# A change to a kernel

A Trainium2 kernel in raw Bass. Each change is traced through the code before it is run; then its result is given, and at the end why.

## The inputs

From the reference program:

~~~python
D_MODEL = 1024
BATCH = 1
SEQ = 1024
DEPTH = 1
CHUNK = 64
HEAD_DIM = 64
RWKV_WIDTH = D_MODEL // 2
RWKV_HEADS = RWKV_WIDTH // HEAD_DIM
ATTN_WIDTH = D_MODEL - RWKV_WIDTH
ATTN_HEADS = ATTN_WIDTH // HEAD_DIM
KV_HEADS = 2
GQA_GROUP = ATTN_HEADS // KV_HEADS
KV_WIDTH = KV_HEADS * HEAD_DIM
WINDOW = 128
WINDOW_CHUNKS = WINDOW // CHUNK
DECAY_LORA = 64
AAA_LORA = 64
GATE_LORA = 128
D_FF = -(-8 * D_MODEL // (3 * 256)) * 256
NORM_EPS = 1e-6
GN_EPS = 64e-5
L2_EPS = 1e-12
NEG_INF = -1e30
RWKV_IN_WIDTH = 3 * RWKV_WIDTH + DECAY_LORA + AAA_LORA + GATE_LORA
IN_WIDTH = RWKV_IN_WIDTH + ATTN_WIDTH + 2 * KV_WIDTH
kernel_name = "hybrid_rwkv7_swa_sink_alibi_block"
_drawn_inputs = setup_inputs
def setup_inputs(seed: int = 0) -> dict:
    key = jax.random.key(seed)
    ks = jax.random.split(key, 24)
    nrm = lambda k, shape, s: jax.random.normal(k, shape, jnp.float32) * s
    L = DEPTH
    return {
        "x": nrm(ks[0], (BATCH, SEQ, D_MODEL), 1.0),
        "norm_mix_g": 1.0 + nrm(ks[1], (L, D_MODEL), 0.02),
        "w_in": nrm(ks[2], (L, D_MODEL, IN_WIDTH), D_MODEL ** -0.5),
        "mu_shift": jax.random.uniform(ks[3], (L, RWKV_IN_WIDTH), jnp.float32),
        "w0": nrm(ks[4], (L, RWKV_WIDTH), 0.5),
        "w_up": nrm(ks[5], (L, DECAY_LORA, RWKV_WIDTH), DECAY_LORA ** -0.5),
        "a0": nrm(ks[6], (L, RWKV_WIDTH), 0.5),
        "a_up": nrm(ks[7], (L, AAA_LORA, RWKV_WIDTH), AAA_LORA ** -0.5),
        "g_up": nrm(ks[8], (L, GATE_LORA, RWKV_WIDTH), GATE_LORA ** -0.5),
        "k_k": 0.85 + nrm(ks[9], (L, RWKV_WIDTH), 0.05),
        "k_a": 1.0 + nrm(ks[10], (L, RWKV_WIDTH), 0.05),
        "r_k": nrm(ks[11], (L, RWKV_HEADS, HEAD_DIM), 0.1),
        "gn_g": 1.0 + nrm(ks[12], (L, RWKV_WIDTH), 0.02),
        "gn_b": nrm(ks[13], (L, RWKV_WIDTH), 0.02),
        "sinks": nrm(ks[14], (L, ATTN_HEADS), 1.0),
        "w_out": nrm(ks[15], (L, D_MODEL, D_MODEL), D_MODEL ** -0.5),
        "norm_ffn_g": 1.0 + nrm(ks[16], (L, D_MODEL), 0.02),
        "w_gate_up": nrm(ks[17], (L, D_MODEL, 2 * D_FF), D_MODEL ** -0.5),
        "w_down": nrm(ks[18], (L, D_FF, D_MODEL), D_FF ** -0.5),
        "norm_final_g": 1.0 + nrm(ks[19], (D_MODEL,), 0.02),
    }
def setup_inputs(seed=0):
    import zlib
    import numpy as np
    out = dict(_drawn_inputs(seed))
    spreads = {}
    factors = {'norm_mix_g': 3.053,
     'k_k': 36.311,
     'gn_g': 21.847,
     'gn_b': 21.98,
     'sinks': 25.272,
     'norm_ffn_g': 4.128,
     'norm_final_g': 8.056}
    for name, (base, spread) in spreads.items():
        noise = np.random.default_rng([zlib.crc32(name.encode()), seed]).standard_normal(out[name].shape)
        drawn = base * np.exp(spread * noise) if base else spread * noise
        out[name] = __import__('jax').numpy.asarray(drawn.astype(out[name].dtype))
    for name, factor in factors.items():
        out[name] = (out[name] * factor).astype(out[name].dtype)
    return out
~~~

## The kernel

This version passes the check below. Parts that the changes do not touch are left out, as marked.

~~~python
from contextlib import ExitStack
import numpy as np
import concourse.bass as bass
from concourse import mybir
ALU = mybir.AluOpType
ACT = mybir.ActivationFunctionType
AX_X = mybir.AxisListType.X
F32 = mybir.dt.float32
F32R = mybir.dt.float32r
U32 = mybir.dt.uint32
P = 128
T = 1024
D = 1024
NT = T // P
KD = D // P
HD = 64
H = 8
NP = H // 2
# ... lines 19 to 21 left out
NIN = NRW + NAT
FF = 2816
HALF = 512
# ... lines 25 to 27 left out
BAND = 192
DECAY = float(np.exp(-0.5))
# ... lines 30 to 32 left out
NEG = -1e30
LEVELS = [16, 32]
C_ID, C_CUM, C_UP, C_LID, C_LEV, C_BLK, C_ONE, C_PAIR, C_END = np.cumsum([0, P, P + 4, 2 * P, 2 * P, 2 * P, P, P, 4]).tolist()
R_MU, R_A0, R_KK, R_KA, R_RK, R_GG, R_GB, R_N1, R_N2, R_END = np.cumsum(
    [0, NRW, NP, NP, NP, NP, NP, NP, KD, KD]).tolist()
def constants():
    s, t = np.arange(P)[:, None], np.arange(P)[None, :]
    mid = P // 2
    c = np.zeros((P, C_END), np.float32)
    c[:, C_ID:C_ID + P] = s == t
    c[:, C_CUM:C_CUM + P + 1] = (s < np.arange(P + 1)[None, :]).astype(np.float32) - (s < mid)
# ... lines 44 to 52 left out
    c[:, C_PAIR:C_PAIR + 2] = s // HD == np.arange(2)[None, :]
    return c
def alibi():
    q, k = np.arange(P)[:, None], np.arange(BAND)[None, :] - HD
    seen = (k // HD <= q // HD) & (k // HD >= q // HD - 1)
# ... lines 58 to 64 stand in the diff
    root = ExitStack()
    def sem(name):
        return root.enter_context(nc.semaphore(name))
    BASE = (nc.sbuf_base + 31) // 32 * 32
    K = 1024
    def at(name, kb, shape, dt=F32):
        return nc.alloc_sbuf_tensor_at(name, shape, dt, offset=BASE + int(kb * K))
# ... lines 72 to 77 left out
    with root:
        bank = [root.enter_context(nc.psum_tensor(f"bank{b}", [P, HALF], F32)) for b in range(8)]
        full = [sem(f"bank_full{b}") for b in range(8)]
        free = [sem(f"bank_free{b}") for b in range(8)]
        class Jobs:
            base = [0] * 8
            def __init__(self, table, ahead=(), late=()):
                table = list(table) + list(ahead) + list(late)
                self.ahead, self.late = dict(ahead), dict(late)
                self.bank_of, self.nth, self.per = dict(table), {}, [0] * 8
                for job, b in table:
                    self.nth[job] = self.per[b]
                    self.per[b] += 1
                self.start = list(Jobs.base)
                for _, b in ahead:
                    self.start[b] += 1
            def end(self, tiles):
                self.last = tiles - 1
                for b in range(8):
                    Jobs.base[b] += self.per[b] * tiles
            def before(self, job, t):
                b = self.bank_of[job]
                n = self.start[b] + self.nth[job]
                if isinstance(t, int):
                    if t == -1 and job in self.ahead:
                        n += sum(other == b for other in self.late.values())
                    if t == self.last and job in self.late:
                        n -= sum(other == b for other in self.ahead.values())
                return t * self.per[b] + n
            def claim(self, pe, job, t):
                b = self.bank_of[job]
                pe.wait_ge(free[b], self.before(job, t))
                return bank[b]
            def done(self, mm, job):
                mm.then_inc(full[self.bank_of[job]], 1)
            def result(self, eng, job, t):
                b = self.bank_of[job]
                eng.wait_ge(full[b], self.before(job, t) + 1)
                return bank[b]
            def emptied(self, eng, job, t):
                eng.wait_ge(free[self.bank_of[job]], self.before(job, t) + 1)
            def read(self, ins, job):
                ins.then_inc(free[self.bank_of[job]], 1)
        class Order:
            def __init__(self, eng, name):
                self.eng, self.sem, self.n, self.turn, self.per = eng, sem(name), 0, 0, 0
            def __call__(self, ins):
                ins.then_inc(self.sem, 1)
                self.n += 1
                self.eng.wait_ge(self.sem, self.turn + self.n)
# ... lines 128 to 131 left out
                self.turn, self.n = t * per, self.origin
            def leave(self, tiles):
                assert self.n == self.origin + self.per
                self.n, self.turn, self.per = self.origin + self.per * tiles, 0, 0
# ... lines 136 to 142 stand in the diff
        ones = cst[:, C_ONE:C_ONE + P]
        arv = at("arv", 8, [P, 16, T])
        rkv, kkn = arv[:, 0:12, :], arv[:, 12:16, :]
        rT, kT, vT = rkv[:, 0:4, :], rkv[:, 4:8, :], rkv[:, 8:12, :]
        hhi, hlo = at("hhi", 56, [P, KD, T], F32R), at("hlo", 88, [P, KD, T], F32R)
        wg = at("wg", 120, [P, 2, T])
# ... lines 149 to 159 left out
        ab = at("ab", 72, [P, NP, T])
        sq = at("sq", 180.5, [P, T])
        sgo = at("sgo", 180.5, [P, 2, W])
        w_upz = at("w_upz", 184.5, [P, W])
# ... lines 164 to 170 stand in the diff
        st8 = at("st8", 148.5, [P, 10, H])
        snk = at("snk", 151.75, [P, H])
        mix = at("mix", 152, [P, 8, T])
        prod = at("prod", 184, [P, 2, HALF])
# ... lines 175 to 180 stand in the diff
        Ts1, Ts2 = at("Ts1", 104, [P, H, P]), at("Ts2", 108, [P, H, P])
        X, XT = at("X", 112, [P, H, P]), at("XT", 116, [P, H, P])
        ein, einv = at("ein", 120, [P, NP, P + 1]), at("einv", 123, [P, NP, P])
        bt, kt_, rs_, us_ = (at(n, kb, [P, W]) for n, kb in (("bt", 126), ("kt", 136), ("rs", 138), ("us", 140)))
        S, Sn = at("S", 142, [P, NP, P]), at("Sn", 144, [P, NP, P])
        oc, osq, on = at("oc", 146, [P, H, HD]), at("osq", 148, [P, H, HD]), at("on", 150, [P, H, HD])
        sgt, vtk = at("sgt", 188, [P, W]), at("vtk", 190, [P, W])
        sm = at("sm", 192, [P, 4, H])
# ... lines 189 to 191 left out
        LA, LV, LM, LY = (at(n, kb, [64, w]) for n, kb, w in (("LA", 203, 320), ("LV", 204.25, 320), ("LM", 205.5, 512),
# ... lines 193 to 201 left out
        rms2 = small[:, 48:56]
# ... lines 203 to 217 left out
        class Ring:
            def __init__(self, tag, kb):
# ... lines 220 to 223 left out
                self.landed = [sem(f"{tag}_landed{s}") for s in range(2)]
                self.hi_ready = sem(f"{tag}_hi")
                self.lo_ready = sem(f"{tag}_lo")
        class Layer:
# ... lines 228 to 235 left out
            def load(self, sp, s, turn, tile, rows=0, first=False):
                if not first:
                    sp.wait_ge(self.ring.lo_ready, 2 * turn + (2 * self.t0 + s - 1))
# ... lines 239 to 251 left out
            def split_lo(self, dve, s, turn):
                dve.wait_ge(self.ring.hi_ready, 2 * turn + (2 * self.t0 + s + 1))
                dve.tensor_tensor(self.ring.lo[:, s, 0:self.kt, :], self.ring.raw[:, s, 0:self.kt, :],
                                  self.ring.hi[:, s, 0:self.kt, :].bitcast(F32), ALU.subtract
                                  ).then_inc(self.ring.lo_ready, 1)
# ... lines 257 to 261 left out
            def half(self, pe, s, half, turn, ahi, alo, ready=None):
                pe.wait_ge(self.ring.lo_ready, 2 * turn + (2 * self.t0 + s + 1))
# ... lines 264 to 273 left out
            def some(self, pe, s, half, turn, ahi, alo, ks, low, high, ready):
                if low == 0:
                    pe.wait_ge(self.ring.lo_ready, 2 * turn + (2 * self.t0 + s + 1))
# ... lines 277 to 297 left out
        class Halves(Layer):
# ... lines 299 to 304 left out
            def products(self, pe, s, turn, ahi, alo, ready=None):
                pe.wait_ge(self.ring.lo_ready, 2 * turn + (2 * self.t0 + s + 1))
# ... lines 307 to 316 left out
        ring1, ring2 = Ring("ring1", RING1), Ring("ring2", RING2)
        def row(ap):
            return ap.rearrange("p a n -> p (a n)")
        s_cst, s_par = sem("s_cst"), sem("s_par")
        s_x = [sem(f"s_x{k}") for k in range(KD)]
        s_sqk, s_acc1, s_rms1, s_c0, s_dg, s_hh, s_hl = (
            sem(f"s1_{n}") for n in ("sqk", "acc", "rms", "c0", "dg", "hh", "hl"))
        s_w0h, s_w0l = sem("s1_w0h"), sem("s1_w0l")
# ... lines 325 to 328 left out
        IN = Layer(ring1, w_in, KD, NIN // 2 - 2, IN1)
        nsh = NRW // 2
        HEAD = 2
        def stage1_sync(sp):
            for k in range(KD):
                sp.dma_start(xin[:, k, :], x_t[:, k, :]).then_inc(s_x[k], 16)
                if k == 0:
                    sp.dma_start(par[:, :], par_in).then_inc(s_par, 16)
# ... lines 337 to 339 left out
        def stage1_scalar(act):
            def high(k):
                act.wait_ge(s_x[k], 16)
                act.activation(hhi[:, k, :], xin[:, k, :], ACT.Copy, scale=par[:, R_N1 + k:R_N1 + k + 1]).then_inc(s_hh, 1)
            def weights(s):
                act.wait_ge(ring1.landed[s], 16)
                act.activation(ring1.hi[:, s, 0:HEAD, :], ring1.raw[:, s, 0:HEAD, :], ACT.Copy).then_inc(s_w0h, 1)
            def rest(s):
                act.activation(ring1.hi[:, s, HEAD:KD, :], ring1.raw[:, s, HEAD:KD, :], ACT.Copy
                               ).then_inc(ring1.hi_ready, 1)
# ... lines 350 to 367 left out
            ins = act.activation(small[:, 8:16], b[:, 0:NT], ACT.Sqrt, bias=small[:, 32:33], scale=1.0 / D)
            JR.read(ins, "col")
        def stage1_tensor(pe):
# ... lines 371 to 381 left out
            for k in range(4):
                ready(k)
                for s in range(2):
                    if k == 0:
                        pe.wait_ge(s_w0l, s + 1)
                    if k == HEAD:
                        pe.wait_ge(ring1.lo_ready, s + 1)
# ... lines 389 to 410 left out
        def stage1_vector(dve):
            dve.memset(small[:, 32:33], EPS).then_inc(s_c0, 1)
            dve.wait_ge(s_par, 16)
            def low(k):
                dve.wait_ge(s_hh, k + 1)
                dve.scalar_tensor_tensor(hlo[:, k, :], xin[:, k, :], par[:, R_N1 + k:R_N1 + k + 1],
                                         hhi[:, k, :].bitcast(F32), ALU.mult, ALU.subtract).then_inc(s_hl, 1)
            def weights(s):
                dve.wait_ge(s_w0h, s + 1)
                dve.tensor_tensor(ring1.lo[:, s, 0:HEAD, :], ring1.raw[:, s, 0:HEAD, :],
                                  ring1.hi[:, s, 0:HEAD, :].bitcast(F32), ALU.subtract).then_inc(s_w0l, 1)
            def rest(s):
                dve.wait_ge(ring1.hi_ready, s + 1)
                dve.tensor_tensor(ring1.lo[:, s, HEAD:KD, :], ring1.raw[:, s, HEAD:KD, :],
                                  ring1.hi[:, s, HEAD:KD, :].bitcast(F32), ALU.subtract).then_inc(ring1.lo_ready, 1)
# ... lines 426 to 442 left out
            dve.reciprocal(small[:, 16:24], small[:, 8:16]).then_inc(s_rms1, 1)
            dve.wait_ge(s_rms1, 1)
            dve.wait_ge(s_cst, 16)
            for t in range(NT):
                dve.tensor_scalar(dg[:, t, :], ident, small[:, 16 + t:17 + t], None, ALU.mult).then_inc(s_dg, 1)
# ... lines 448 to 451 left out
        s_shift, s_att, s_z2, s_ks = sem("s_shift"), sem("s_att"), sem("s_z2"), sem("s_ks")
        s_wd, s_gd, s_ssp = sem("s_wd"), sem("s_gd"), sem("s_ssp")
        s_aup, s_wup, s_gup, s_sgo, s_vd = sem("s_aup"), sem("s_wup"), sem("s_gup"), sem("s_sgo"), sem("s_vd")
        s_sgd = [sem("s_sgd0"), sem("s_sgd1")]
        s_zd = sem("s_zd")
        s_rnx, s_tm, s_gm = sem("s4_rnx"), sem("s4_tm"), sem("s4_gm")
        s_sqr, s_nrm, s_root, s_rn, s_prod = (sem(f"s4_{n}") for n in ("sq", "nrm", "root", "rn", "prod"))
# ... lines 459 to 461 left out
        def stage2_sync(sp):
# ... lines 463 to 476 left out
            sp.dma_start(a_upz[HD:P, :], a_up[0]).then_inc(s_aup, 16)
            sp.wait_ge(s_shift, NRW + 1)
            sp.dma_start(w_upz[0:HD, :], w_up[0]).then_inc(s_wup, 16)
            sp.dma_start(w0b[:, :], w0.to_broadcast([P, W])).then_inc(s_wup, 16)
# ... lines 481 to 493 left out
        def stage2_gpsimd(pool):
# ... lines 495 to 497 left out
            pool.memset(a_upz[0:HD, :], 0.0).then_inc(s_z2, 1)
# ... lines 499 to 502 left out
        def stage2_scalar(act):
# ... lines 504 to 508 left out
            def squares(p):
                if p:
                    act.wait_ge(s_ssp, p)
                act.activation(sq[:, :], kT[:, p, :], ACT.Square, scale=par[:, R_KK + p:R_KK + p + 1]).then_inc(s_sqr, 1)
# ... lines 513 to 518 left out
            def decay(*tiles):
                for n in tiles:
                    VT.emptied(act, f"sg{n}", 0)
                    act.activation(sgo[:, n % 2, :], sgo[:, n % 2, :], ACT.Sigmoid).then_inc(s_sgo, 1)
            act.wait_ge(s_shift, NRW + 1)
            act.activation(wg[0:HD, 0, :], wg[0:HD, 0, :], ACT.Tanh).then_inc(s_wd, 1)
            act.activation(wg[:, 1, :], wg[:, 1, :], ACT.Sigmoid).then_inc(s_gd, 1)
# ... lines 526 to 545 left out
        def stage2_vector(dve):
            order = Order(dve, "shift_order")
# ... lines 548 to 568 left out
            for i, layer in enumerate((IN0, IN1)):
                order.tile(i, 2)
# ... lines 571 to 574 left out
            with dve.Fori(2, nsh - 1) as i:
                order.tile(i, 2)
# ... lines 577 to 587 left out
            for s, dst in ((0, kk2[:, 0, HD:]), (1, vpad[:, HD:HD + T])):
                IN.split_lo(dve, s, nsh + 1)
                for half in range(2):
                    normed(dst[:, half * HALF:(half + 1) * HALF], s, half, nsh)
                IN.J.emptied(dve, f"{s}0", nsh)
                IN.J.emptied(dve, f"{s}1", nsh)
                dve.sem_inc(s_att, 2)
            b = VT.result(dve, "ss", 0)
            VT.read(dve.tensor_scalar(rn, b[:, 0:8 * NT], L2_EPS * L2_EPS, None, ALU.max), "ss")
# ... lines 597 to 601 left out
            def decay(*tiles):
                for n in tiles:
# ... lines 604 to 606 left out
                    VT.read(dve.tensor_tensor(sgo[:, n % 2, :], b[:, :], w0b[:, :], ALU.add), f"sg{n}")
            dve.wait_ge(s_wup, 32)
            IN.split_lo(dve, 0, nsh + 2)
            queries(0, nsh + 1)
            decay(0, 1)
            queries(1, nsh + 1)
            decay(2, 3)
# ... lines 614 to 620 stand in the diff
        def stage2_tensor(pe):
            with pe.Fori(2, nsh) as i:
                for s in range(2):
                    IN.products(pe, s, i, hhi, hlo)
            def values(*tiles):
                for n in tiles:
                    b = VT.claim(pe, f"v{n}", 0)
                    for p in range(NP):
                        mm = pe.transpose(b[:, p * P:(p + 1) * P], vT[:, p, n * P:(n + 1) * P], ident)
                    VT.done(mm, f"v{n}")
            def sums(p):
                if p == 0:
                    VT.claim(pe, "ss", 0)
# ... lines 634 to 638 left out
                mm.then_inc(s_ssp, 1) if p < NP - 1 else VT.done(mm, "ss")
            def attention_values():
                pe.wait_ge(s_att, 4)
                for n in range(3):
                    b = VT.claim(pe, f"vt{n}", 0)
# ... lines 644 to 646 left out
                    VT.done(mm, f"vt{n}")
            def decay(*tiles):
                for n in tiles:
                    b = VT.claim(pe, f"sg{n}", 0)
                    VT.done(pe.matmul(b[:, :], wg[:, 0, n * P:(n + 1) * P], w_upz[:, :], start=True, stop=True), f"sg{n}")
# ... lines 652 to 660 left out
                        pe.wait_ge(s_wd, 1)
                        pe.wait_ge(s_wup, 32)
                        pe.wait_ge(s_z2, 3)
                    decay(2 * n - 12, 2 * n - 11)
# ... lines 665 to 671 stand in the diff
            def __init__(self, order):
                self.at, count = {}, list(Jobs.base)
                for job, t, b in order:
                    self.at[job, t] = b, count[b]
                    count[b] += 1
                Jobs.base = count
            def claim(self, pe, job, t):
                b, n = self.at[job, t]
                pe.wait_ge(free[b], n)
                return bank[b]
            def done(self, mm, job, t):
                mm.then_inc(full[self.at[job, t][0]], 1)
            def result(self, eng, job, t):
                b, n = self.at[job, t]
                eng.wait_ge(full[b], n + 1)
                return bank[b]
            def bank(self, job, t):
                return bank[self.at[job, t][0]]
            def emptied(self, eng, job, t):
                b, n = self.at[job, t]
# ... lines 692 to 703 stand in the diff
        order3 += [("b0", 0, 2), ("b1", 0, 3), ("b2", 0, 2), ("b3", 0, 3)]
        A = Plan(order3)
        def straight(body):
            for t in range(-2, NT):
                body(t, t >= 0, -1 <= t < NT - 1, t + 2 < NT)
        def unit(n):
            return n % NP, slice(n // NP * HALF, (n // NP + 1) * HALF)
# ... lines 711 to 720 stand in the diff
                sp.dma_start(bass.AP(d_i.tensor, o + T * P, [[8, P], [1, 8]]), pt[:, 0, 0, 0, 0:8]).then_inc(s_zd, 16)
        def stage3_gpsimd(pool):
            IN.J.result(pool, "11", IN.n - 1)
            pool.memset(pt[:, :, :, :, :], 0.0).then_inc(s_z2, 1)
            pool.wait_ge(s_z2, 4)
            for t in range(NT):
                pool.wait_ge(s_rcp, t + 1)
                for h in range(4, H):
                    pool.tensor_scalar(sb[t % 3][:, h, :], sb[t % 3][:, h, :], st8[:, 5 + 4 * (t % 2), h:h + 1], None,
                                       ALU.mult).then_inc(s_pg, 1)
# ... lines 731 to 734 left out
        def stage3_tensor(pe):
            def scores(m, *gs):
                for g in gs:
                    b = [A.claim(pe, f"sc{2 * g + e}", m) for e in range(2)]
                    for i in range(2):
                        for e in range(2):
                            r = slice(HD * e, HD * e + HD)
                            mm = pe.matmul(b[e][:, i * BAND:(i + 1) * BAND], att[r, 2 * g + i, m * P:(m + 1) * P],
                                           kk2[r, g ^ e, m * P:m * P + BAND], start=i == 0, stop=i == 1,
                                           skip_group_check=True)
                            if i:
                                A.done(mm, f"sc{2 * g + e}", m)
            def gates(*ns):
                for n in ns:
                    b = B.claim(pe, f"a{n}", 0)
                    p, c = unit(n)
                    B.done(pe.matmul(b[:, :], a_upz[:, p * P:(p + 1) * P], wg[:, 0, c], start=True, stop=True), f"a{n}")
            pe.wait_ge(s_ks, 32)
# ... lines 753 to 764 stand in the diff
                n, m = t + 1, t + 2
                def transposes(p):
                    if not live:
                        return
                    if p >= 2:
                        pe.wait_ge(s_pg, 4 * t + 2 * p - 2)
                    b = A.claim(pe, f"pt{p}", t)
                    for e in range(2):
                        h = 2 * p + e
                        pe.transpose(b[:, e * P:(e + 1) * P], sb[t % 3][:, h, 0:P], ident)
                    for e in range(2):
                        h = 2 * p + e
                        mm = pe.transpose(b[0:HD, (2 + e) * P:(3 + e) * P], sb[t % 3][:, h, P:BAND], ident)
                    A.done(mm, f"pt{p}", t)
                def values(p):
# ... lines 780 to 788 left out
                    mm.then_inc(s_pv, 1) if p < NP - 1 else A.done(mm, "pv", t)
                if t < -1:
                    return
                if prep:
                    pe.wait_ge(s_rnx, n + 1)
                    b = A.claim(pe, "rn", n)
                    for j in range(4):
                        mm = pe.transpose(b[:, j * P:(j + 1) * P], rnx[:, n % 2, j, :, :].rearrange("p a n -> p (a n)"),
                                          ident)
                    A.done(mm, "rn", n)
# ... lines 799 to 804 stand in the diff
                    pe.wait_ge(s_pn, t + 1)
                    transposes(0)
                if ahead:
# ... lines 808 to 813 left out
                if prep:
                    pe.wait_ge(s_prod, n + 1)
                    b = A.claim(pe, "bs", n)
                    A.done(pe.matmul(b[:, :], ones_blk, prod[:, n % 2, :], start=True, stop=True), "bs", n)
                if live:
                    A.claim(pe, "pv", t)
# ... lines 820 to 822 left out
                if t == NT - 3:
                    against(pe, "b", ab, 0, 0)
                transposes(3)
                values(2)
                values(3)
                if t == NT - 3:
# ... lines 829 to 838 stand in the diff
                act.activation(rnx[:, n % 2, :, :, :], v.unsqueeze(3).to_broadcast([P, 4, 2, HD]), ACT.Copy
                               ).then_inc(s_rnx, 1)
            def key_scale(n):
                p, c = unit(n)
# ... lines 843 to 853 stand in the diff
                n = t + 1
                def exps(*hs):
                    if not prep:
                        return
                    k = 2 + 4 * (n % 2)
                    for h in hs:
                        if h == 0:
                            act.wait_ge(s_mx, 2 * n + 2)
                            act.activation(st8[:, k + 2, :], st8[:, k, :], ACT.Exp).then_inc(s_pe, 1)
                        act.activation(sb[n % 3][:, h, :], sb[n % 3][:, h, :], ACT.Exp, bias=st8[:, k + 1, h:h + 1],
                                       accum_out=st8[:, k + 3, h:h + 1]).then_inc(s_pe, 1)
                def mixed(t):
                    b = A.result(act, "pv", t)
                    A.read(act.activation(mix[:, NP:2 * NP, t * P:(t + 1) * P], b[:, :].rearrange("p (a n) -> p a n", a=NP),
                                          ACT.Copy), "pv", t)
                def copies(p):
# ... lines 870 to 875 left out
                    ins = act.activation(row(pt[0:HD, p % 2, 1, :, :]), b[0:HD, 2 * P:4 * P], ACT.Copy)
                    A.read(ins, f"pt{p}", t)
# ... lines 878 to 881 left out
                if live:
                    p, c = unit(t)
                    act.wait_ge(s_gm, t + 1)
                    A.read(act.activation(vT[:, p, c], bank[7][:, :], ACT.Copy, scale=par[:, R_GG + p:R_GG + p + 1]), "g", t)
                if n + 1 < NT:
# ... lines 887 to 894 stand in the diff
                copies(0)
                exps(4, 5)
                copies(1)
                exps(6, 7)
                copies(2)
                copies(3)
# ... lines 901 to 906 left out
            straight(body)
        def stage3_vector(dve):
            order = Order(dve, "prep_order")
# ... lines 910 to 917 stand in the diff
                if live:
                    k = 5 + 4 * (t % 2)
                    pr = sb[t % 3]
                    dve.wait_ge(s_pe, 9 * t + 9)
                    order(dve.tensor_tensor(st8[:, k, :], st8[:, k, :], st8[:, k - 1, :], ALU.add))
                    dve.reciprocal(st8[:, k, :], st8[:, k, :]).then_inc(s_rcp, 1)
                    dve.wait_ge(s_rcp, t + 1)
                    dve.tensor_tensor(pr[:, 0:4, :], pr[:, 0:4, :], st8[:, k, 0:4].unsqueeze(2).to_broadcast([P, 4, BAND]),
                                      ALU.mult).then_inc(s_pn, 1)
                if t == NT - 2:
                    masked(dve, "b", NB[0], 0, 2, 3)
                if prep:
                    b = A.result(dve, "rn", n)
                    A.read(dve.scalar_tensor_tensor(kkn[:, p, c], kT[:, p, c], par[:, R_KK + p:R_KK + p + 1], b[:, :],
                                                    ALU.mult, ALU.mult), "rn", n)
                    A.emptied(dve, "rn", n)
                    dve.wait_ge(s_tm, n + 1)
                    order(dve.tensor_tensor(kT[:, p, c], kT[:, p, c], tm[:, n % 2, :], ALU.mult))
                    if n >= 2:
                        A.result(dve, "bs", n - 2)
# ... lines 938 to 961 stand in the diff
                    b = A.result(dve, "g", n)
                    dve.scalar_tensor_tensor(mix[:, p, c], mix[:, p, c], par[:, R_GB + p:R_GB + p + 1], b[:, :],
# ... lines 964 to 969 stand in the diff
                    dve.wait_ge(s_z5, 2)
                    masked(dve, "b", NB[0], 0, 0, 1)
            straight(body)
# ... lines 973 to 975 left out
        IMAGE = H * 8 * IMG
# ... lines 977 to 997 left out
        s_m, s_mlo, s_xr = sem("s_mhi"), sem("s_mlo"), sem("s_xr")
        MIX_ORDER = [4, 5, 6, 7, 0, 1, 2, 3]
        (s_z5, s_seen, s_mix, s_sgt, s_vtk, s_prep, s_fac, s_img, s_lane, s_inv16, s_img2, s_xt, s_S, s_oc, s_osq,
         s_var, s_rstd, s_on, s_r, s_rlow, s_u, s_ulow) = (
            sem(f"s5_{n}") for n in ("zero", "seen", "mix", "sg", "v", "prep", "fac", "image", "lane", "inv16", "image2",
# ... lines 1003 to 1011 left out
        def cumulative(pe, t):
            pe.wait_ge(s_sgt, 16 * t + 16)
            for j in range(2):
                b = C.claim(pe, f"cum{j}", t)
# ... lines 1016 to 1019 left out
                C.done(mm, f"cum{j}", t)
        def against(pe, kind, src, t, g):
            pe.wait_ge(s_prep, 4 * t + 4)
            b = [C.claim(pe, f"{kind}{2 * g + e}", t) for e in range(2)]
            for i in range(2):
                for e in range(2):
# ... lines 1026 to 1029 left out
                    if i:
                        C.done(mm, f"{kind}{2 * g + e}", t)
        def exponentials(act, t, *js):
            for j in js:
                b = C.result(act, f"cum{j}", t)
                if t:
# ... lines 1036 to 1042 stand in the diff
                ins = act.activation((einv if t else einv0)[:, c, :], v[:, :, 1:P + 1], ACT.Exp, scale=DECAY)
                C.read(ins, f"cum{j}", t)
        def prepare(dve, t):
# ... lines 1046 to 1056 stand in the diff
        def mix_high(act, n):
            k = MIX_ORDER[n]
            act.activation(mhi[:, k, :], mix[:, k, :], ACT.Copy).then_inc(s_m, 1)
        def mix_low(dve, n):
# ... lines 1061 to 1063 left out
        up = cst[:, C_UP:C_UP + 2 * P].bitcast(U32).unsqueeze(1).to_broadcast([P, 2, 2 * P])
        def masked(dve, kind, m, t, *gs):
            for g in gs:
                h0 = 4 * (g // 2) + g % 2
                b = C.result(dve, f"{kind}{g}", t)
                dve.sem_inc(s_seen, 1)
                ins = dve.copy_predicated(m[:, h0:h0 + 3:2, :, :].rearrange("p h a n -> p h (a n)"), up,
                                          b[:, :].rearrange("p (h n) -> p h n", h=2))
                C.read(ins, f"{kind}{g}", t)
        def stage5_sync(sp):
            def gather(t):
# ... lines 1075 to 1078 left out
                sp.dma_start(bass.AP(d_n.tensor, 0, [[P, P], [8 * IMG, H], [1, P]]), NB[t % 2][:, :, 1, :]
# ... lines 1080 to 1085 left out
            def scatter(t):
# ... lines 1087 to 1096 left out
                sp.dma_start(X[:, :, :], bass.AP(d_i.tensor, P, [[2 * P, P], [8 * IMG2, H], [1, P]])).then_inc(s_xl, 16)
                if t:
                    C.result(sp, "U", t - 1)
                sp.dma_start(XT[:, :, :], bass.AP(d_i.tensor, 0, [[2 * P, P], [8 * IMG2, H], [1, P]])).then_inc(s_xt, 16)
# ... lines 1101 to 1129 left out
        def stage5_gpsimd(pool):
            cleared(pool, 5, 8)
            pool.wait_ge(s_z5, 8)
            for t in range(NT):
                pool.wait_ge(s_var, t + 1)
                pool.sem_inc(s_seen, 1)
                pool.tensor_scalar(rstd, var, 1.0 / HD, GN_EPS, ALU.mult, ALU.add).then_inc(s_rstd, 1)
                pool.wait_ge(s_rstd, 2 * t + 1)
                pool.tensor_tensor(rstd, rstd, expo, ALU.pow).then_inc(s_rstd, 1)
        def stage5_tensor(pe):
# ... lines 1140 to 1149 left out
            def corners(n, t):
                for g in range(2):
                    b = C.claim(pe, f"t{n}{g}", t)
                    if n == 1:
                        pe.wait_ge(s_xl, 16 * t + 16)
# ... lines 1155 to 1270 left out
        def stage5_scalar(act):
# ... lines 1272 to 1282 left out
            for t in range(NT):
# ... lines 1284 to 1304 left out
                else:
                    C.emptied(act, "S", t)
                    act.wait_ge(s_fac, t + 1)
                    for p in range(NP):
                        ins = act.activation(S[:, p, :], Sn[:, p, :], ACT.Copy, scale=facs[:, t + 1, p:p + 1])
                    ins.then_inc(s_S, 1)
# ... lines 1311 to 1314 left out
        def stage5_vector(dve):
            order = Order(dve, "rec_order")
# ... lines 1317 to 1331 left out
            def lanes(t):
# ... lines 1333 to 1357 left out
                for w, count in ((4, 2), (8, 1)):
                    at_ = [(2 * w * (BLK + 1) * q, w ** 3 * q, w * w * q) for q in range(count)]
                    for o, cu, sq_ in at_:
                        ins = dve.tensor_tensor(cube(cu, w), left(block(LA, o + w, w), w),
# ... lines 1362 to 1365 left out
                    for o, cu, sq_ in at_:
                        ins = dve.tensor_tensor(cube(cu, w), left(block(LV, o, w), w), right(square(sq_, w), w), ALU.mult)
                    order(ins)
                    for o, cu, sq_ in at_:
                        ins = dve.tensor_reduce(block(LV, o + w, w), cube(cu, w), AX_X, ALU.add)
# ... lines 1371 to 1378 left out
            def outputs(t):
# ... lines 1380 to 1384 left out
                dve.tensor_tensor(mix[:, 0:NP, tok(t)], oc[:, :, :].rearrange("p (a b) n -> p a (b n)", a=NP),
                                  mix[:, 0:NP, tok(t)], ALU.add).then_inc(s_mix, 1)
# ... lines 1387 to 1396 left out
            for t in range(NT):
# ... lines 1398 to 1418 left out
                if not last:
# ... lines 1420 to 1422 left out
                    for e in range(2):
                        r = slice(HD * e, HD * e + HD)
                        ins = dve.tensor_tensor(Sn[r, :, r], b[r, :].rearrange("p (a n) -> p a n", a=NP)[:, :, r],
# ... lines 1426 to 1433 left out
                ins = dve.tensor_tensor(oc[:, :, :], o, mean.unsqueeze(2).to_broadcast([P, H, HD]), ALU.subtract)
# ... lines 1435 to 1440 left out
                dve.tensor_reduce(var, osq[:, :, :], AX_X, ALU.add).then_inc(s_var, 1)
# ... lines 1442 to 1446 left out
        s_x1, s_xsq, s_x1hi, s_x1lo, s_acc, s_dg2 = (sem(f"s6_{n}") for n in ("x1", "xsq", "x1hi", "x1lo", "acc", "diag"))
# ... lines 1448 to 1507 left out
        def stage6_scalar(act):
# ... lines 1509 to 1511 left out
            def scaled(k):
                act.wait_ge(s_xs[k], 16)
                act.wait_ge(s_x1lo, k + 1)
                act.activation(x1[:, k, :], x1[:, k, :], ACT.Copy, scale=par[:, R_N2 + k:R_N2 + k + 1]).then_inc(s_xscale, 1)
            for k in range(KD):
# ... lines 1517 to 1519 left out
                act.activation(x1hi[:, k, :], x1[:, k, :], ACT.Copy, scale=par[:, R_N2 + k:R_N2 + k + 1]).then_inc(s_x1hi, 1)
# ... lines 1521 to 1534 left out
        def stage6_vector(dve):
# ... lines 1536 to 1543 left out
            for k in range(KD):
# ... lines 1545 to 1557 left out
                dve.scalar_tensor_tensor(x1lo[:, k, :], x1[:, k, :], par[:, R_N2 + k:R_N2 + k + 1],
                                         x1hi[:, k, :].bitcast(F32), ALU.mult, ALU.subtract).then_inc(s_x1lo, 1)
# ... lines 1560 to 1569 left out
            for t in range(NT):
                dve.tensor_scalar(dg2[:, t, :], ident, rms2[:, t:t + 1], None, ALU.mult).then_inc(s_dg2, 1)
            block_sums(dve, 3, 4)
        s_gat, s_sil, s_hida, s_hidb, s_hh7, s_hl7 = (
            sem(f"s7_{n}") for n in ("gat", "sil", "hid_a", "hid_b", "hh", "hl"))
        s_spill = [sem("s7_spill0"), sem("s7_spill1")]
        s_xs, s_xscale = [sem(f"s7_x1spill{i}") for i in range(KD)], sem("s7_x1scaled")
        s_tb, s_thi, s_tlo = (sem(f"s7_{n}") for n in ("tb", "thi", "tlo"))
        s_raw, s_sums, s_ahi, s_alo, s_part = [sem("s7_raw0"), sem("s7_raw1")], sem("s7_sums"), sem("s7_ahi"), sem(
            "s7_alo"), sem("s7_part")
        s_p1, s_p5, s_u2, s_u3 = (sem(f"s7_{n}") for n in ("p1", "p5", "u2", "u3"))
        s_c22, s_added = sem("s7_c22"), sem("s7_added")
        s_land = [sem(f"s7_land{i}") for i in range(5)]
        s_xr2 = [sem("s7_x1back0"), sem("s7_x1back1")]
# ... lines 1584 to 1638 left out
        def stage7_sync(sp):
# ... lines 1640 to 1657 left out
            sp.wait_ge(ring2.lo_ready, 2 * (GUC.t0 + 1) + 2)
# ... lines 1659 to 1705 left out
        def stage7_gpsimd(pool):
            for n in range(PAIRS):
# ... lines 1708 to 1713 left out
                pool.tensor_tensor(sum1[:, :], r[:, 2, :], r[:, 3, :], ALU.add).then_inc(s_sums, 1)
# ... lines 1715 to 1816 left out
        def stage7_vector(dve):
# ... lines 1818 to 1820 left out
            def gate(f):
                for half, c in enumerate((lows, highs)):
                    b = GUC.J.result(dve, f"0{half}", f)
                    if f:
                        dve.wait_ge(s_sil, 2 * f - 1 + half)
                    GUC.J.read(dve.tensor_tensor(gat[half][:, :], b[:, :], rsb2[:, c], ALU.mult), f"0{half}")
                    GUC.J.emptied(dve, f"0{half}", f)
                    dve.sem_inc(s_gat, 1)
# ... lines 1829 to 1861 left out
            for n in range(PAIRS):
# ... lines 1863 to 1868 left out
                dve.tensor_tensor(gat[1][:, :], y, p1[n % 2], ALU.add).then_inc(s_u2, 1)
# ... lines 1870 to 1883 left out
                dve.tensor_tensor(h[:, highs], y, p1[n % 2], ALU.add).then_inc(s_u3, 1)
# ... lines 1885 to 1888 left out
                dve.tensor_tensor(h[:, highs], h[:, highs], p5, ALU.add).then_inc(s_c22, 1)
# ... lines 1890 to 1898 left out
                dve.tensor_tensor(gat[1][:, :], gat[1][:, :], rsb2[:, highs], ALU.mult).then_inc(s_gat, 1)
# ... lines 1900 to 1909 left out
                dve.tensor_tensor(h[:, highs], h[:, highs], sil[:, highs], ALU.mult).then_inc(s_hidb, 1)
                V.emptied(dve, "Y", n)
                dve.tensor_tensor(h[:, lows], h[:, lows], sil[:, lows], ALU.mult).then_inc(s_hida, 1)
# ... lines 1913 to 1918 left out
            def add(layer, s, turn):
                for half in range(2):
# ... lines 1921 to 1925 left out
                    dve.tensor_tensor(v, tmp, v, ALU.add).then_inc(s_added, 1)
# ... lines 1927 to 1945 left out
        def stage7_tensor(pe):
# ... lines 1947 to 1949 left out
            early, late = slice(0, HALF), slice(HALF, T)
# ... lines 1951 to 2000 left out
        s_gf, s_sq8, s_sum, s_rms, s_inv, s_fa, s_fb, s_out = (
            sem(f"s8_{n}") for n in ("gain", "sq", "sum", "rms", "inv", "fin_a", "fin_b", "out"))
# ... lines 2003 to 2012 left out
        def stage8_sync(sp):
            for turn in range(1, KD):
                for s in range(2):
                    LAST.load(sp, s, turn, 2 * turn % KD + s, rows=first_of[2])
                if turn == 1:
                    DN[1].J.result(sp, "11", DN[1].n - 1)
                    sp.dma_start(gfin[:, :], norm_final_g.unsqueeze(0).to_broadcast([P, D])).then_inc(s_gf, 16)
# ... lines 2020 to 2026 left out
        def stage8_scalar(act):
# ... lines 2028 to 2031 left out
            def root(u):
                c = slice(*UNITS[u])
                act.wait_ge(s_sum, u + 1)
                act.activation(st[:, 2, c], st[:, 2, c], ACT.Sqrt, bias=small[:, 32:33], scale=1.0 / D).then_inc(s_rms, 1)
            def first_columns(u):
                act.wait_ge(s_inv, u + 1)
                for t in range(*UNITS[u]):
                    act.activation(fin[:, t, 0:HALF], xo[:, t, :], ACT.Copy, scale=st[:, 3, t:t + 1]).then_inc(s_fa, 1)
# ... lines 2040 to 2061 left out
        def stage8_vector(dve):
            def add(s, turn):
# ... lines 2064 to 2070 left out
                dve.tensor_tensor(v, tmp, v, ALU.add).then_inc(s_added, 1)
# ... lines 2072 to 2078 left out
            def total(u):
                t0, t1 = UNITS[u]
                dve.wait_ge(s_sq8, 8 * (t0 // 4) + 4 + t1 - 4 * (t0 // 4))
                dve.tensor_tensor(st[:, 2, t0:t1], st[:, 0, t0:t1], st[:, 1, t0:t1], ALU.add).then_inc(s_sum, 1)
# ... lines 2083 to 2165 left out
~~~

## The check

Each version is built for the chip and then run in the instruction-level simulator with its race detector on. The run must end, and the outputs must be finite and agree with the reference within bounds. A version can fail by a data race, a semaphore race, a deadlock, NaN or inf, wrong values, a read of memory that it has not written, or a refusal by the build. The simulator fills memory that was never written with NaN and refuses most reads of bytes that still belong to an earlier tile. The race detector takes semaphore waits and drains, with what follows from them, as order. Queue order serves between TensorE's matmuls and transposes, except in the row-tile case below; on another engine it does not order a compute instruction's write after an earlier compute instruction's read, whatever the distance. It also counts as data races, when nothing orders them, two engines on one PSUM bank and 32-partition quadrant, reads included; two matmuls from different row tiles of one tiling mode into one bank and quadrant; and two Pool instructions in which different Q7 cores both read or both write the same 16 partitions, the cores being counted from each operand's start partition. A wait on an engine's compute instruction covers its earlier compute instructions. Most reads of SBUF or PSUM bytes last written under another tensor's name are refused, padding included.

## Change 1, to the kernel above

~~~diff
--- before.py
+++ after.py
@@ -58,7 +58,7 @@
     b = np.zeros((P, H * BAND), np.float32)
     for h in range(H):
         slope = np.float32(2.0 ** (-8.0 * (h + 1) / H))
-        b[:, h * BAND:(h + 1) * BAND] = np.where(seen, -slope * np.abs(q - k), NEG) * HD ** 0.5
+        b[:, h * BAND:(h + 1) * BAND] = np.where(seen, -slope * np.abs(q - k), NEG)
     return b
 def hybrid_block(nc, x_t, par_in, w_in, w0, w_up, a_up, g_up, sinks, w_out, w_gate_up, w_down, norm_final_g,
                  consts, bias_in, out):
@@ -136,7 +136,7 @@
         cst = at("cst", 0, [P, C_END])
         par = at("par", 7.0625, [P, R_END])
         small = at("small", 7.375, [P, 128])
-        omka = small[:, 40:40 + NP]
+        omka, half_ka, half_a0 = small[:, 40:40 + NP], small[:, 56:56 + NP], small[:, 60:60 + NP]
         rn = small[:, 64:128]
         ident = cst[:, C_ID:C_ID + P]
         ones_blk = cst[:, C_BLK:C_BLK + P]
@@ -164,7 +164,7 @@
         w0b = at("w0b", 186.5, [P, W])
         a_upz = at("a_upz", 205.5, [P, W])
         gup = at("gup", 94, [P, W])
-        bias = at("bias", 96, [P, H, BAND])
+        bias, bias0 = at("bias", 96, [P, H, BAND]), at("bias0", 152, [P, H, BAND])
         pt = at("pt", 108, [P, 2, 2, 2, P])
         tm = at("tm", 112, [P, 2, HALF])
         vo = at("vo", 149.5, [P, W])
@@ -175,6 +175,7 @@
         sb = [at("scores0", 88, [P, H, BAND]), at("scores1", 197, [P, H, BAND]), at("scores2", 102, [P, H, BAND])]
         rnx = at("rnx", 116, [P, 2, 4, 2, HD])
         sgt0, einv0, ecs0 = at("sgt0", 197, [P, W]), at("einv0", 149.5, [P, NP, P]), small[:, 44:48]
+        ein0 = at("ein0", 203, [P, NP, P + 1])
         gT = vT
         KB = at("KB", 88, [P, H, 2, P])
         NB = [at("NB0", 128, [P, H, 2, P]), at("NB1", 96, [P, H, 2, P])]
@@ -614,7 +615,9 @@
             IN.split_lo(dve, 1, nsh + 2)
             decay(4, 5, 6, 7)
             queries(0, nsh + 2)
-            order(dve.tensor_scalar(omka, par[:, R_KA:R_KA + NP], -1.0, 1.0, ALU.mult, ALU.add))
+            order(dve.tensor_scalar(omka, par[:, R_KA:R_KA + NP], -0.5, 1.0, ALU.mult, ALU.add))
+            order(dve.tensor_scalar(half_ka, par[:, R_KA:R_KA + NP], 0.5, None, ALU.mult))
+            order(dve.tensor_scalar(half_a0, par[:, R_A0:R_A0 + NP], 0.5, None, ALU.mult))
             dve.wait_ge(s_root, 1)
             dve.reciprocal(rn, rn).then_inc(s_rn, 1)
             queries(1, nsh + 2)
@@ -665,7 +668,7 @@
             for turn in range(nsh, NIN // 2):
                 for s in range(2):
                     IN.products(pe, s, turn, hhi, hlo, after=lambda half: last_turns(turn, s, half))
-        s_bias, s_snk, s_xl = sem("s_bias"), sem("s_snk"), sem("s5_x")
+        s_bias, s_near, s_xl = sem("s_bias"), sem("s_bias_and_sinks"), sem("s5_x")
         s_mx, s_pe, s_pn, s_pv = (sem(f"s3_{n}") for n in ("mx", "exp", "norm", "pv"))
         s_rcp, s_pg = sem("s3_recip"), sem("s3_norm_low")
         class Plan:
@@ -692,12 +695,13 @@
                 eng.wait_ge(free[b], n + 1)
             def read(self, ins, job, t):
                 ins.then_inc(free[self.at[job, t][0]], 1)
-        B = Jobs([(f"a{n}", 4 + n % 4) for n in range(8)])
+        B = Jobs([(f"a{n}", 4 + n) for n in range(4)])
         B.end(1)
         order3 = [(f"sc{p}", 0, p) for p in range(NP)] + [("cum0", 0, 4), ("cum1", 0, 5)]
         for t in range(-1, NT):
             n = t + 1
             order3 += [("rn", n, 0)] if n < NT else []
+            order3 += [("late", n, 6)] if n < 4 else []
             order3 += [(f"sc{p}", n + 1, p) for p in range(NP)] if n + 1 < NT else []
             order3 += [("bs", n, 1), ("g", n, 7)] if n < NT else []
             order3 += [(f"pt{p}", t, 4 + p % 2) for p in range(NP)] + [("pv", t, 6)] if t >= 0 else []
@@ -711,10 +715,12 @@
         def stage3_sync(sp):
             sp.wait_ge(s_sgd[0], 16)
             sp.dma_start(sgt0[:, :], sg_dram[0:P, :]).then_inc(s_sgt, 16)
+            sp.wait_ge(ring1.lo_ready, 2 * ring1.turns)
+            sp.dma_start(bias0[:, :, :], bias_in.rearrange("p (h n) -> p h n", h=H)).then_inc(s_near, 16)
+            sp.dma_start(snk[:, :], sinks.to_broadcast([P, H])).then_inc(s_near, 16)
             IN.J.result(sp, "11", IN.n - 1)
+            sp.dma_start(gup[:, :], g_up[0]).then_inc(s_gup, 16)
             sp.dma_start(bias[:, :, :], bias_in.rearrange("p (h n) -> p h n", h=H)).then_inc(s_bias, 16)
-            sp.dma_start(gup[:, :], g_up[0]).then_inc(s_gup, 16)
-            sp.dma_start(snk[:, :], sinks.to_broadcast([P, H])).then_inc(s_snk, 16)
             sp.wait_ge(s_z2, 4)
             for o in (0, (T + 8) * P):
                 sp.dma_start(bass.AP(d_i.tensor, o, [[T, P], [1, T]]), pt.rearrange("p a b c n -> p (a b c n)")).then_inc(s_zd, 16)
@@ -753,12 +759,11 @@
             for half in range(2):
                 IN.J.emptied(pe, f"0{half}", IN.n - 1)
             scores(0, 0)
-            pe.wait_ge(s_aup, 16)
-            gates(0, 1, 2, 3)
             for half in range(2):
                 IN.J.emptied(pe, f"1{half}", IN.n - 1)
             scores(0, 1)
-            gates(4, 5, 6, 7)
+            pe.wait_ge(s_aup, 16)
+            gates(0, 1, 2, 3)
             pe.wait_ge(s_gup, 16)
             VT.emptied(pe, "vt2", 0)
             def body(t, live, prep, ahead):
@@ -799,6 +804,10 @@
                     b = A.claim(pe, "g", n)
                     A.done(pe.matmul(b[:, :], gup[:, unit(n)[0] * P:(unit(n)[0] + 1) * P], wg[:, 1, unit(n)[1]],
                                      start=True, stop=True), "g", n)
+                    if n < 4:
+                        b = A.claim(pe, "late", n)
+                        A.done(pe.matmul(b[:, :], a_upz[:, unit(n)[0] * P:(unit(n)[0] + 1) * P],
+                                         wg[:, 0, unit(n + NP)[1]], start=True, stop=True), "late", n)
                 if t == -1:
                     cumulative(pe, 0)
                 if live:
@@ -829,10 +838,9 @@
                     against(pe, "b", ab, 0, 1)
             straight(body)
         def stage3_scalar(act):
-            for n in range(8):
+            def gate(n, b):
                 p, c = unit(n)
-                b = B.result(act, f"a{n}", 0)
-                B.read(act.activation(ab[:, p, c], b[:, :], ACT.Sigmoid, bias=par[:, R_A0 + p:R_A0 + p + 1]), f"a{n}")
+                return act.activation(ab[:, p, c], b[:, :], ACT.Tanh, bias=half_a0[:, p:p + 1], scale=0.5)
             act.wait_ge(s_rn, 1)
             def spread(n):
                 v = rn.rearrange("p (t h) -> p t h", h=H)[:, 4 * (n // NP):4 * (n // NP) + 4, 2 * (n % NP):2 * (n % NP) + 2]
@@ -843,11 +851,14 @@
                 if n >= 2:
                     act.wait_ge(s_prod, n - 1)
                 act.activation(tm[:, n % 2, :], ab[:, p, c], ACT.Identity, bias=omka[:, p:p + 1],
-                               scale=par[:, R_KA + p:R_KA + p + 1]).then_inc(s_tm, 1)
+                               scale=half_ka[:, p:p + 1]).then_inc(s_tm, 1)
             for n in range(2):
                 act.wait_ge(s_sgd[n], 16 * NT // 2)
+            IN.J.result(act, "11", IN.n - 1)
             spread(0)
-            for n in range(8):
+            for n in range(4):
+                B.read(gate(n, B.result(act, f"a{n}", 0)), f"a{n}")
+            for n in range(4):
                 B.emptied(act, f"a{n}", 0)
             key_scale(0)
             def body(t, live, prep, ahead):
@@ -887,8 +898,12 @@
                     if n:
                         A.result(act, "rn", n - 1)
                     spread(n + 1)
+                    if n + 1 >= NP:
+                        A.emptied(act, "late", n + 1 - NP)
                     key_scale(n + 1)
                 exps(0, 1)
+                if n < 4:
+                    A.read(gate(n + NP, A.result(act, "late", n)), "late", n)
                 if t > 0:
                     mixed(t - 1)
                 exps(2, 3)
@@ -910,8 +925,7 @@
             IN.J.result(dve, "11", IN.n - 1)
             for n in range(2):
                 dve.wait_ge(s_sgd[n], 16 * NT // 2)
-            dve.wait_ge(s_bias, 16)
-            dve.wait_ge(s_snk, 16)
+            dve.wait_ge(s_near, 32)
             def body(t, live, prep, ahead):
                 n, m = t + 1, t + 2
                 p, c = unit(n)
@@ -938,24 +952,22 @@
                     dve.scalar_tensor_tensor(prod[:, n % 2, :], rT[:, p, c], par[:, R_RK + p:R_RK + p + 1], kT[:, p, c],
                                              ALU.mult, ALU.mult).then_inc(s_prod, 1)
                 if ahead:
-                    sc, k = sb[m % 3], 2 + 4 * (m % 2)
+                    sc, k, dist = sb[m % 3], 2 + 4 * (m % 2), bias0 if m < 2 else bias
+                    if m == 2:
+                        dve.wait_ge(s_bias, 16)
                     if m >= 3:
                         A.result(dve, f"pt{NP - 1}", m - 3)
-                    c0 = HD if m == 0 else 0
-                    if m == 0:
-                        dve.memset(sc[:, :, 0:HD], NEG)
                     for q in range(NP):
+                        h0 = 4 * (q // 2) + q % 2
                         b = A.result(dve, f"sc{q}", m)
-                        for i in range(2):
-                            h = 4 * (q // 2) + q % 2 + 2 * i
-                            ins = dve.tensor_tensor_reduce(sc[:, h, c0:BAND], b[:, i * BAND + c0:(i + 1) * BAND],
-                                                           bias[:, h, c0:BAND], HD ** -0.5, snk[:, h:h + 1], ALU.add, ALU.max,
-                                                           st8[:, 1, h:h + 1])
+                        ins = dve.scalar_tensor_tensor(sc[:, h0:h0 + 3:2, :],
+                                                       b[:, 0:2 * BAND].rearrange("p (a n) -> p a n", a=2), HD ** -0.5,
+                                                       dist[:, h0:h0 + 3:2, :], ALU.mult, ALU.add)
                         A.read(ins, f"sc{q}", m)
                 if t == NT - 4:
                     prepare(dve, 0)
                 if prep:
-                    order(dve.scalar_tensor_tensor(ab[:, p, c], kkn[:, p, c], -1.0, ab[:, p, c], ALU.mult, ALU.mult))
+                    order(dve.scalar_tensor_tensor(ab[:, p, c], ab[:, p, c], 1.0, kkn[:, p, c], ALU.add, ALU.mult))
                     b = A.result(dve, "bs", n)
                     A.read(dve.tensor_tensor(mix[:, p, c], b[:, :], vT[:, p, c], ALU.mult), "bs", n)
                     A.emptied(dve, "bs", n)
@@ -964,6 +976,10 @@
                                              ALU.add, ALU.mult).then_inc(s_gm, 1)
                 if ahead:
                     A.emptied(dve, f"sc{NP - 1}", m)
+                    if m == 0:
+                        order(dve.memset(sc[:, :, 0:HD], NEG))
+                    order(dve.tensor_reduce(st8[:, 0, :], sc[:, :, :], AX_X, ALU.max))
+                    order(dve.tensor_tensor(st8[:, 1, :], st8[:, 0, :], snk[:, :], ALU.max))
                     dve.tensor_tensor(st8[:, k, :], snk[:, :], st8[:, 1, :], ALU.subtract).then_inc(s_mx, 1)
                     dve.tensor_scalar(st8[:, k + 1, :], st8[:, 1, :], -1.0, None, ALU.mult).then_inc(s_mx, 1)
                 if t == NT - 3:
@@ -1036,7 +1052,7 @@
                     act.wait_ge(s_prep, 4 * t)
                 v = b[:, 0:2 * (P + 1)].rearrange("p (a n) -> p a n", a=2)
                 c = slice(2 * j, 2 * j + 2)
-                act.activation(ein[:, c, :], v[:, :, :], ACT.Exp, scale=-DECAY)
+                act.activation((ein if t else ein0)[:, c, :], v[:, :, :], ACT.Exp, scale=-DECAY)
                 act.activation(ecs[:, t, c] if t else ecs0[:, c], v[:, :, P], ACT.Exp, scale=-DECAY)
                 if t:
                     act.activation(ems[:, t, c], v[:, :, 0], ACT.Exp, scale=DECAY)
@@ -1046,11 +1062,11 @@
             c = tok(t)
             C.emptied(dve, "cum0", t)
             C.emptied(dve, "cum1", t)
-            rising = einv if t else einv0
-            dve.tensor_tensor(ab[:, :, c], ab[:, :, c], rising[:, :, :], ALU.mult).then_inc(s_prep, 1)
+            rising, falling = (einv, ein) if t else (einv0, ein0)
+            dve.scalar_tensor_tensor(ab[:, :, c], ab[:, :, c], -0.5, rising[:, :, :], ALU.mult, ALU.mult).then_inc(s_prep, 1)
             to_rho, to_alpha = (ar7[:, 0, :, :], ar7[:, 1, :, :]) if t == NT - 1 else (rT[:, :, c], kkn[:, :, c])
-            dve.tensor_tensor(to_alpha, kkn[:, :, c], ein[:, :, 0:P], ALU.mult).then_inc(s_prep, 1)
-            dve.tensor_tensor(to_rho, rT[:, :, c], ein[:, :, 1:P + 1], ALU.mult).then_inc(s_prep, 1)
+            dve.tensor_tensor(to_alpha, kkn[:, :, c], falling[:, :, 0:P], ALU.mult).then_inc(s_prep, 1)
+            dve.tensor_tensor(to_rho, rT[:, :, c], falling[:, :, 1:P + 1], ALU.mult).then_inc(s_prep, 1)
             dve.tensor_tensor(kT[:, :, c], kT[:, :, c], rising[:, :, :], ALU.mult).then_inc(s_prep, 1)
             if t:
                 dve.tensor_tensor(facs[:, t, :], ecs[:, t - 1, :] if t > 1 else ecs0, ems[:, t, :], ALU.mult).then_inc(s_fac, 1)
~~~

### Trace

1. Inventory, in diff order.
   - `alibi` drops `* HD ** 0.5`.
   - `half_ka` is `small[:, 56:60]` and `half_a0` is `small[:, 60:64]`.
   - `bias0` is at 152 KiB and `ein0` at 203 KiB.
   - `omka` becomes 1 - 0.5·ka, with two new DVE products.
   - `s_snk` is replaced by `s_near`.
   - `B` shrinks to four jobs on banks 4..7; new jobs `late` 0..3 go on bank 6 in `order3`.
   - Stage 3 sync loads `bias0` and `snk` earlier, and `gup` before `bias`.
   - PE issues four gates up front and four late ones in the body.
   - ScalarE uses Tanh in place of Sigmoid, waits for job "11", and adds the late gate in the body.
   - DVE replaces `tensor_tensor_reduce` by `scalar_tensor_tensor` plus a reduce, and changes the `ab` formula.
   - `exponentials` and `prepare` use `ein0` at t = 0 and a factor -0.5.

2. Algebra. With h = tanh(0.5·x + 0.5·a0), the sigmoid is 0.5 + 0.5·h. `tm` = 1 - 0.5·ka + 0.5·ka·h equals 1 - ka + ka·sigmoid. `(ab + 1) * kkn` is twice sigmoid·kkn, and the -0.5 in `prepare` restores -sigmoid·kkn. The score is now psum·0.125 + bias, so dropping the factor 8 from the bias is consistent. Values agree.

3. New scalars. Are `half_ka` and `half_a0` written before ScalarE reads them? Both are DVE `order(...)` instructions ahead of `dve.reciprocal(rn, rn).then_inc(s_rn, 1)`, and ScalarE has `act.wait_ge(s_rn, 1)` before any gate. `rms2` ends at column 56 and `rn` begins at 64, so the columns abut their printed neighbours. Other users of `small` are in left-out lines.

4. `bias0` takes 8·192·4 = 6144 bytes, 152 to 158 KiB, under `mix[:, 0:2]`. Can the first `mix` write overtake the last `bias0` read? The last read is at t = -1 (m = 1). The same body then runs `order(dve.scalar_tensor_tensor(ab[:, p, c], ...))`, whose wait covers the earlier DVE reads, before `mix[:, 0, 0:512]` is written. From m = 2 `dist` is `bias`, after `s_bias`. The loads reach 16 + 16 = 32 on `s_near`, and DVE waits for 32. What held 152 KiB and 151.75 KiB earlier depends on `RING1` and lines not printed, so nothing is concluded there.

5. `ein0` takes 4·129·4 = 2064 bytes from 203 KiB, ending before `a_upz` at 205.5; `scores1` ends at 203. It keeps ScalarE off `wg[:, 0]` at 120 KiB, which late gates still read. `LA` and `LV` share its bytes, but their first writes are in unseen lines.

6. Do `ab` writes hit `hhi` (56 to 88 KiB) while PE still reads it? `IN.J.result(act, "11", IN.n - 1)` precedes `spread(0)` and the gates, and matmuls complete in program order, as the Trainium skill states for TensorE. This also covers `rnx` at 116 KiB over `hlo`.

7. New DVE score instruction. It has one PSUM input and one SBUF input, which is legal: the skill's limit is one tensor input from PSUM. The `memset` of columns 0:64 at m = 0 follows `A.emptied(dve, "sc3", 0)`, which covers the writes before it. The reduce, max and subtract are chained by `order`. That chain closes.

8. Bank 6, by hand. `order3` adds for each t first `late` n = t + 1 (n < 4), later `pv` t (t >= 0). The sequence is late0 (t = -1), late1, pv0 (t = 0), late2, pv1 (t = 1), late3, pv2 (t = 2), pv3, and so on. With c the count at the start, the positions are late0 c, late1 c+1, pv0 c+2, late2 c+3, pv1 c+4. `Plan.claim` waits `free[6]` to reach the position, so all earlier jobs on the bank must have been read.

9. PE order agrees with that list: `late` is issued in the prep block right after `g`, and `A.claim(pe, "pv", t)` comes further down the same body. ScalarE must free the bank in the same order. Does it?
   - Body t = -1 (n = 0): `exps(0, 1)`, then the gate on late0. PE claim is c, already satisfied, and the read brings `free[6]` to c+1.
   - Body t = 0 (n = 1): late1 needs c+1, which is there; the gate reads it and `free[6]` becomes c+2. PE claims pv0 at c+2 and fills it. `if t > 0` is false, so `mixed` is not called.
   - Body t = 1 (n = 2): PE reaches `A.claim(pe, "late", 2)`, a wait for `free[6] >= c+3`. The missing increment is the read of pv0.

10. Who reads pv0? Only `mixed(0)`, whose `A.read(..., "pv", t)` increments `free[6]`. ScalarE calls it in body t = 1 through `if t > 0: mixed(t - 1)`. The line above it is now `if n < 4: A.read(gate(n + NP, A.result(act, "late", n)), "late", n)`. With n = 2 that makes ScalarE wait `full[6] >= c+4`, that is for late2 to finish, before it reaches `mixed(0)`.

11. So PE cannot issue late2 until pv0 is read, and ScalarE cannot read pv0 until late2 is full. Could another route break the ring? `full[6]` grows only by the done increments of bank 6 jobs: late0, late1 and pv0 give c+3, and the fourth is late2 itself. `free[6]` stands at c+2. Both engines run their streams in order, so a later `mixed(0)` cannot slip ahead of the blocked activation. An earlier printed call of `mixed` does not exist. Lines 878 to 881 and 901 to 906 are left out, but a second read of pv0 there would disturb every later count on bank 6.

12. Could t = 1 be skipped? `straight` runs t from -2 to 7 in Python, `prep` holds for -1 <= t < 7, and n = 2 < 4. The wait is emitted on every schedule.

13. Remaining places. `key_scale(n + 1)` from n + 1 = 4 waits for `emptied` of late0, done long before. DVE's `ab` read follows `s_tm`, which follows that activation. The four `B` gates count 1 per bank and are emptied before `key_scale(0)`. Nothing wrong found in these.

14. Weighing. The algebra, the scalars and the visible lifetimes hold. Left-out lines leave some doubt about the early bytes of `bias0` and `snk`. The bank 6 ring between PE and ScalarE at t = 1 is certain on the printed lines. The forecast is a stop in stage 3, with PE waiting to claim late2 and ScalarE waiting for its result.

Verdict before the run: it deadlocks (chance of passing: 3 in 100).

### Result

The version deadlocked.

~~~text
DeadlockException: Deadlock detected!
simulate(): machine quiescent with 38 timeline(s) still parked — deadlock:
  core 0 I-1956: parked on SemWait { wait: SyncWait { sync_type: semaphore, id: 114, ant_name: Some("bank_free6"), wait_mode: sem_ge_imm, wait_value: Some(11), wait_reg: None }, receive_overhead_ns: 29 }
  core 0 I-262: parked on SemWait { wait: SyncWait { sync_type: semaphore, id: 103, ant_name: Some("bank_full3"), wait_mode: sem_ge_imm, wait_value: Some(18), wait_reg: None }, receive_overhead_ns: 0 }
  core 0 I-781: parked on SemWait { wait: SyncWait { sync_type: semaphore, id: 173, ant_name: Some("s3_recip"), wait_mode: sem_ge_imm, wait_value: Some(3), wait_reg: None }, receive_overhead_ns: 35 }
[cut]
~~~

## Trying a fix

Steps 9 to 11 found this. `bank_free6` parked at 11 is PE claiming `late` 2, so c is 8 and `free[6]` stands at 10. ScalarE's matching wait, `full[6]` at 12, lies in the cut part. `mixed(t - 1)` must precede the late gate.

~~~diff
--- before.py
+++ after.py
@@ -903,8 +903,8 @@
                     key_scale(n + 1)
                 exps(0, 1)
+                if t > 0:
+                    mixed(t - 1)
                 if n < 4:
                     A.read(gate(n + NP, A.result(act, "late", n)), "late", n)
-                if t > 0:
-                    mixed(t - 1)
                 exps(2, 3)
                 copies(0)
~~~

ScalarE now reads bank 6 in `order3`'s order: late0, late1, pv0, late2, pv1, late3, pv2. `mixed(0)` needs only pv0, filled in body 0, and `exps(0, 1)` needs DVE's body 0, so neither waits on late2. Counts and allocations stay as they were. The stop may have hidden a later race, most likely over `ein0` and `LA`, or over the bytes of `bias0`; the printed lines show none. Chance of passing: 87 in 100.

The patched version passed the check.

The run confirms the swap on the simulator, with no deadlock, race or wrong value; the patched version was not run on a chip. The patch cures the fault: ScalarE's reads now follow `order3` on bank 6. It adds no wait and takes back no part of the change; it gives up only the late gate's place ahead of `mixed(t - 1)`. The forecast's doubts over `ein0` and `bias0` did not show.

## Why change 1 failed

The deciding rule is the code's own: `Plan.claim` waits until every earlier job on the bank has been read, so ScalarE has to read a bank's jobs in `order3`'s order. Before the change the printed `order3` put only `pv` jobs on bank 6, so a read delayed to the next body had no other job between. A chip would likely hang too (not run): these are real semaphore waits, and the Trainium skill's page on TensorE makes ScalarE's queue strict FIFO.

The trace in hindsight. The forecast was right. Steps 8 to 11 decided it, and their positions and counts recount correctly. Step 9's "already satisfied" holds because PE claims "g" on bank 7 first, and ScalarE reads a3 there after a2. Steps 3, 4 and 5 left doubts to unseen lines, as did step 11 about further `mixed` calls. The pass of the patched version settles these for the check, since its only change is the position of the gate.

To carry over. When a new job joins a PSUM bank's claim order, check that the consuming engine reads that bank's jobs in the same order, including reads delayed by one iteration such as `mixed(t - 1)`.
